# A change to a kernel

A Trainium2 kernel in raw Bass. Each change is traced through the code before it is run; then its result is given, and at the end why.

## The inputs

From the reference program:

~~~python
D_MODEL = 2048
BATCH = 1
SEQ = 512
DEPTH = 1
MIX_WIDTH = D_MODEL
ATTN_WIDTH = MIX_WIDTH // 2
LRU_WIDTH = MIX_WIDTH - ATTN_WIDTH
HEAD_DIM = 128
N_ATTN_HEADS = ATTN_WIDTH // HEAD_DIM
N_LRU_BLOCKS = 8
LRU_BLOCK = LRU_WIDTH // N_LRU_BLOCKS
CONV_WIDTH = 4
LRU_C = 8.0
Q_BLOCK = 128
D_FF = -(-8 * D_MODEL // (3 * 256)) * 256
IN_WIDTH = 3 * ATTN_WIDTH + 2 * LRU_WIDTH
RMS_EPS = 1e-6
kernel_name = "hymba_stickbreak_rglru_swiglu_sandwich"
_drawn_inputs = setup_inputs
def setup_inputs(seed: int = 0) -> dict:
    key = jax.random.key(seed)
    ks = jax.random.split(key, 20)
    f32 = jnp.float32
    def normal(k, shape, fan_in):
        return jax.random.normal(k, shape, f32) * (fan_in ** -0.5)
    def gain(k, shape):
        return 1.0 + 0.02 * jax.random.normal(k, shape, f32)
    def small(k, shape):
        return 0.01 * jax.random.normal(k, shape, f32)
    x = jax.random.normal(ks[0], (BATCH, SEQ, D_MODEL), f32)
    u = jax.random.uniform(ks[10], (DEPTH, LRU_WIDTH), f32, 0.9, 0.999)
    a0 = u ** (1.0 / LRU_C)
    lru_lambda = jnp.log(a0) - jnp.log1p(-a0)
    return {
        "x": x,
        "pre_mix_norm": gain(ks[1], (DEPTH, D_MODEL)),
        "post_mix_norm": gain(ks[2], (DEPTH, D_MODEL)),
        "pre_ffn_norm": gain(ks[3], (DEPTH, D_MODEL)),
        "post_ffn_norm": gain(ks[4], (DEPTH, D_MODEL)),
        "w_in": normal(ks[5], (DEPTH, D_MODEL, IN_WIDTH), D_MODEL),
        "conv_w": normal(ks[6], (DEPTH, CONV_WIDTH, LRU_WIDTH), CONV_WIDTH),
        "conv_b": small(ks[7], (DEPTH, LRU_WIDTH)),
        "w_rgate": normal(ks[8], (DEPTH, N_LRU_BLOCKS, LRU_BLOCK, LRU_BLOCK), LRU_BLOCK),
        "b_rgate": small(ks[9], (DEPTH, LRU_WIDTH)),
        "w_igate": normal(ks[11], (DEPTH, N_LRU_BLOCKS, LRU_BLOCK, LRU_BLOCK), LRU_BLOCK),
        "b_igate": small(ks[12], (DEPTH, LRU_WIDTH)),
        "lru_lambda": lru_lambda,
        "attn_out_norm": gain(ks[13], (DEPTH, ATTN_WIDTH)),
        "lru_out_norm": gain(ks[14], (DEPTH, LRU_WIDTH)),
        "w_out": normal(ks[15], (DEPTH, MIX_WIDTH, D_MODEL), MIX_WIDTH),
        "w_ffn_gate": normal(ks[16], (DEPTH, D_MODEL, D_FF), D_MODEL),
        "w_ffn_up": normal(ks[17], (DEPTH, D_MODEL, D_FF), D_MODEL),
        "w_ffn_down": normal(ks[18], (DEPTH, D_FF, D_MODEL), D_FF),
    }
def setup_inputs(seed=0):
    import zlib
    import numpy as np
    out = dict(_drawn_inputs(seed))
    spreads = {}
    factors = {'post_mix_norm': 3.351,
     'pre_ffn_norm': 3.552,
     'post_ffn_norm': 17.421,
     'b_rgate': 26.828,
     'b_igate': 8.0,
     'attn_out_norm': 15.42,
     'lru_out_norm': 16.86}
    for name, (base, spread) in spreads.items():
        noise = np.random.default_rng([zlib.crc32(name.encode()), seed]).standard_normal(out[name].shape)
        drawn = base * np.exp(spread * noise) if base else spread * noise
        out[name] = __import__('jax').numpy.asarray(drawn.astype(out[name].dtype))
    for name, factor in factors.items():
        out[name] = (out[name] * factor).astype(out[name].dtype)
    return out
~~~

## The kernel

This version passes the check below. Parts that the changes do not touch are left out, as marked.

~~~python
from contextlib import ExitStack
import concourse.bass as bass
from concourse import mybir
F32 = mybir.dt.float32
F32R = mybir.dt.float32r
ALU = mybir.AluOpType
ACT = mybir.ActivationFunctionType
AX_X = mybir.AxisListType.X
P = 128
HEADS = 8
PARAMS = 8
EPS = 1e-6
# ... lines 13 to 18 left out
        self.before, self.here = 0, 0
# ... lines 20 to 25 left out
        self.before, self.here = index * per_pass + (self.start - first * per_pass), 0
    def end(self, passes, per_pass):
        assert self.here == per_pass, (self.here, per_pass)
        self.before, self.here = self.start + passes * per_pass, 0
def decoder_layer(nc, x, col_gains, g_post_mix, g_post_ffn, w_in, lru_params, w_rgate,
                  w_igate, w_out, w_gate, w_up, w_down, out):
    SEQ, D = x.shape
    TB = SEQ // P
    KT = D // P
    W = D // HEADS // 2
    HALF = D // 2
    NC = 512
    NN = D // NC
    KC = NC // P
    CH = KC * NC
    GROUPS = w_gate.shape[1] // NC
    SCALE = float(W) ** -0.5
    assert W == P and CH == KT * P and SEQ == 512 and KT == 16
    C_OUT = 5 * HEADS
    C_FFN = C_OUT + NN * (KT // KC)
    C_LAST = C_FFN + 12 * GROUPS
    ROW = {0: (0, 512), 1: (512, 384), 2: (1024, 256), 3: (896, 128)}
    SC = 1280
    ctx = ExitStack()
    with ctx:
        def sb(name, shape, dt=F32, stack=ctx):
            return stack.enter_context(nc.sbuf_tensor(name, shape, dt))
        def sem(name):
            return ctx.enter_context(nc.semaphore(name))
        bank = [ctx.enter_context(nc.psum_tensor(f"bank{i}", [P, 512], F32)) for i in range(3)]
        scores3 = ctx.enter_context(nc.psum_tensor("scores3", [P, 3, 512], F32))
        bank += [scores3[:, i, :] for i in range(3)]
        bank += [ctx.enter_context(nc.psum_tensor(f"bank{i}", [P, 512], F32)) for i in (6, 7)]
        bank = [b[:, :] for b in bank]
        z_all = scores3[:, :, :].rearrange("p a b -> p (a b)")
        SET_A = [bank[i] for i in (0, 1, 2, 7)]
        SET_B = [bank[i] for i in (3, 4, 5, 6)]
        BABA, ABAB = [SET_B, SET_A] * 2, [SET_A, SET_B] * 2
# ... lines 64 to 69 stand in the diff
        act_hi = sb("act_hi", [P, KT, SEQ], F32R)
        act_lo = sb("act_lo", [P, KT, SEQ], F32R)
        ident = sb("ident", [P, P])
        ones = sb("ones", [P, P])
        gains = sb("gains", [P, 3, KT])
        in_gain, y_gain, ffn_gain = (gains[:, n, :] for n in range(3))
        stat = sb("stat", [P, 64])
        sums = stat[:, 0:4 * TB].rearrange("p (t n) -> p t n", n=4)
        total, mean_sq, root, rstd = (stat[:, 16 + 4 * n:20 + 4 * n] for n in range(4))
        half_mean, half_root, half_rstd = ([stat[:, 32 + 8 * n + 4 * w:36 + 8 * n + 4 * w] for w in range(2)]
                                           for n in range(3))
        with ExitStack() as head:
            x_in = sb("x_in", [P, TB, D], stack=head)
            square0 = sb("square0", [P, 2, NC], stack=head)
            diag0 = sb("diag0", [P, TB, P], stack=head)
        with ExitStack() as mix:
            sb("over_x_in", [P, TB, D], stack=mix)
            sb("over_square0", [P, 2, NC], stack=mix)
            sb("over_diag0", [P, TB, P], stack=mix)
            row_scale = sb("row_scale", [P, SEQ], stack=mix)
        with ExitStack() as mix:
            y_raw = sb("y_raw", [P, KT, SEQ], stack=mix)
            ssq = sb("ssq", [P, 2, SEQ], stack=mix)
            sq_t = sb("sq_t", [P, SEQ], stack=mix)
            sb("over_row_scale", [P, SEQ], stack=mix)
            prm_all = sb("prm_all", [P, HEADS, PARAMS + 2], stack=mix)
# ... lines 96 to 120 left out
            gelu_t = sb("gelu_t", [P, SEQ], stack=mix)
            ya_t = sb("ya_t", [P, SEQ], stack=mix)
        with ExitStack() as tail:
            mixed = sb("mixed", [P, TB, D], stack=tail)
            resid = sb("resid", [P, TB, D], stack=tail)
            square = sb("square", [P, NC], stack=tail)
            row_scale2 = sb("row_scale2", [P, SEQ], stack=tail)
            with ExitStack() as mid:
                gain1 = sb("gain1", [P, D], stack=mid)
# ... lines 130 to 134 left out
            with ExitStack() as end:
                sb("over_h_hi", [P, KC, SEQ], F32R, stack=end)
                sb("over_h_lo", [P, KC, SEQ], F32R, stack=end)
                gain3 = sb("gain3", [P, D], stack=end)
# ... lines 139 to 151 left out
        turned = sem("turned")
# ... lines 153 to 179 left out
        ya_stored = sem("ya_stored")
# ... lines 181 to 186 left out
        ri_ready = sem("ri_ready")
        ua_ready = sem("ua_ready")
        v2_ready = sem("v2_ready")
        mult_ready = sem("mult_ready")
        gelu_ready = sem("gelu_ready")
        yl_ready = sem("yl_ready")
# ... lines 193 to 198 stand in the diff
        mixed_squared = sem("mixed_squared")
        mixed_scaled = sem("mixed_scaled")
        last_out = sem("last_out")
        resid_loaded = sem("resid_loaded")
        gain1_loaded = sem("gain1_loaded")
        resid_ready = sem("resid_ready")
# ... lines 205 to 215 left out
        stored = sem("stored")
# ... lines 217 to 219 left out
        final_ready = [sem(f"final_ready{n}") for n in range(4)]
        block = ctx.enter_context(nc.Block())
        def rows(w, r0, c0):
            return w[bass.ds(r0, NC), bass.ds(c0, NC)].rearrange("(k p) n -> p k n", p=P)
# ... lines 224 to 226 left out
        def _(sp):
            def load(half, off, src, k):
                if not (isinstance(half, int) and 2 * half + off < 2):
                    sp.wait_ge(split_ready, 2 * half + off - 1)
                dst = w_raw[:, off % 2, :].rearrange("p (k n) -> p k n", k=k)
                sp.dma_start(dst, src).then_inc(raw_loaded[off % 2], 16)
            def load_gates(h, slot):
                for n, w in enumerate((w_rgate, w_igate)):
                    sp.dma_start(gate_w[:, slot, n, :], w[bass.ds(h, 1)].rearrange("a c d -> (a c) d"))\
                        .then_inc(gate_w_loaded[slot], 16)
            x_rows = x.rearrange("(t p) d -> p t d", p=P)
            sp.dma_start(gains[:, :, :], col_gains).then_inc(gains_loaded, 16)
            sp.dma_start(prm_all[:, :, 0:PARAMS], lru_params).then_inc(gains_loaded, 16)
            for q in range(4):
                if q == 2:
                    load(0, 0, lead(0), KT)
                cols = slice(q * NC, (q + 1) * NC)
                sp.dma_start(x_in[:, :, cols], x_rows[:, :, cols]).then_inc(x_loaded[q], 16)
# ... lines 245 to 247 left out
            def head_pair(half, h0, last):
                for u in range(2):
                    h = h0 + u
                    for j in range(5):
# ... lines 252 to 254 left out
                        elif not (last and u == 1):
                            load(half, off, lead((h + 1) * P + (j - 3) * HALF), KT)
                        else:
                            load(half, off, rows(w_out, FIRST_KC[j - 3] * NC, 0), KC)
                        if j == 2 and not (isinstance(h, int) and h in (0, HEADS - 1)):
                            sp.wait_ge(gates_ready, h)
                            load_gates(h + 1, (u + 1) % 2)
            head_pair(0, 0, False)
            with sp.Fori(1, HEADS // 2 - 1) as t:
                head_pair(5 * t, 2 * t, False)
            head_pair(5 * (HEADS // 2 - 1), HEADS - 2, True)
            for c in range(C_OUT + 2, C_FFN):
                n, kc = divmod(c - C_OUT, KC)
                load(c // 2, c % 2, rows(w_out, (FIRST_KC[kc] if n == 0 else kc) * NC, n * NC), KC)
                if c >= C_OUT + 6 and c < C_OUT + 10:
                    q = c - C_OUT - 6
                    if q == 0:
                        sp.wait_ge(rstd_ready, 2)
                        sp.dma_start(gain1[:, :], g_post_mix.partition_broadcast(P)).then_inc(gain1_loaded, 16)
                    sp.dma_start(resid[:, q, :], x_rows[:, q, :]).then_inc(resid_loaded, 16)
            def load_in(half, off, w, i):
                for kc in range(KC):
                    load(half, off + kc, rows(w, kc * NC, i * NC), KC)
            def load_down(half, off, i):
                for n in range(NN):
                    load(half, off + n, rows(w_down, i * NC, n * NC), KC)
            load_in(C_FFN // 2, 0, w_gate, 0)
            load_in(C_FFN // 2, 4, w_up, 0)
            with sp.Fori(1, GROUPS) as i:
                half = C_FFN // 2 - 2 + 6 * i
                load_in(half, 0, w_gate, i)
                load_down(half, 4, i - 1)
                load_in(half, 8, w_up, i)
            load_down((C_LAST - 4) // 2, 0, GROUPS - 1)
# ... lines 289 to 297 stand in the diff
                (lh, ll), (rh, rl) = lhs, rhs
                pe.matmul(ps, lh, rh, start=start, stop=False, skip_group_check=shared)
                pe.matmul(ps, lh, rl, start=False, stop=False, skip_group_check=shared)
                return pe.matmul(ps, ll, rh, start=False, stop=stop, skip_group_check=shared)
            def column_tile(half, off, ps, first=False, kts=range(KT), halfway=None):
                pe.wait_ge(split_ready, 2 * half + off + 1)
                for kt in kts:
                    if kt == KT // 2 and halfway is not None:
                        halfway()
                    if first:
                        pe.wait_ge(turned_lo, max(kt, 8) + 1)
                    cols = slice(kt * P, (kt + 1) * P)
                    mm = products(ps, (w_hi[:, off % 2, cols], w_lo[:, off % 2, cols]),
                                  (act_hi[:, kt, :], act_lo[:, kt, :]), kt == 0, kt == KT - 1)
                if kts[-1] == KT - 1:
                    mm.then_inc(chunk_used, 1)
            def turn(source, kt, bnk):
                for tb in range(TB):
                    mm = pe.transpose(bnk[:, tb * P:(tb + 1) * P], source[:, tb, kt * P:(kt + 1) * P],
                                      ident[:, :])
                mm.then_inc(turned, 1)
            pe.wait_ge(consts_ready, 1)
            for kt in range(KT):
                if kt % 4 == 0:
                    pe.wait_ge(x_loaded[kt // 4], 16)
                if kt >= 8:
                    pe.wait_ge(turned_lo, kt - 7)
                if kt == 12:
                    column_tile(0, 0, bank[0], True, range(KT // 2))
                turn(x_in, kt, bank[kt % 8])
# ... lines 328 to 333 left out
            def scores(h):
                pe.wait_ge(q_ready, h + 1)
                pe.wait_ge(k_ready, h + 1)
                for b, (o, n) in ROW.items():
                    mm = products(z_all[:, o:o + n], (diag(k_hi, b), diag(k_lo, b)),
                                  (q_hi[:, SEQ - n:SEQ], q_lo[:, SEQ - n:SEQ]), b < 3, False, True)
                mm.then_inc(scores_ready, 1)
            def turn_v(h):
# ... lines 342 to 344 left out
                for b in range(TB):
                    mm = pe.transpose(diag(bank[6], b), diag(vT, b), ident[:, :])
                mm.then_inc(v_turned, 1)
            def suffix(h):
                pe.wait_ge(stick_ready, h + 1)
                for kb, (o, n) in ROW.items():
                    for jb in range(kb, TB):
                        at, m = ROW[jb]
                        for part in (soft_hi, soft_lo):
                            mm = pe.matmul(z_all[:, o + n - m:o + n], (tri_neg if jb == kb else ones_neg)[:, :],
                                           part[:, at:at + m], start=False, stop=part is soft_lo,
                                           skip_group_check=True)
                mm.then_inc(logw_ready, 1)
            def attend(h):
                pe.wait_ge(v_ready, h + 1)
                pe.wait_ge(weight_lo_ready, h + 1)
                for b, (o, n) in ROW.items():
                    mm = products(bank[6][:, SEQ - n:SEQ], (diag(v_hi, b), diag(v_lo, b)),
                                  (soft_hi[:, o:o + n], soft_lo[:, o:o + n]), b == 0, b == TB - 1, True)
                mm.then_inc(av_ready, 1)
            def gates(h, turn_no, slot, banks=GATE_BANKS):
                pe.wait_ge(xc_ready, h + 1)
                pe.wait_ge(gate_w_loaded[slot], 32 * turn_no)
                for n in range(2):
                    mm = pe.matmul(bank[banks[n]], gate_w[:, slot, n, :], xc[:, :], start=True, stop=True)
                mm.then_inc(gates_ready, 1)
            def head_of(half, h0, t, u, last=False):
                h, off = h0 + u, 5 * u
                first = isinstance(h, int) and h == 0
                if not first:
                    pe.wait_ge(x_out, h)
                column_tile(half, off + 1, bank[1],
                            halfway=(lambda: across(0, diag0, bank[7])) if first else None)
                pe.wait_ge(q_out, h + 1)
                column_tile(half, off + 2, bank[0])
                if not first:
                    pe.wait_ge(ri_ready, 2 * h)
                scores(h)
                pe.wait_ge(k_out, h + 1)
                column_tile(half, off + 3, bank[1])
                turn_v(h)
                if not first:
                    pe.wait_ge(g_out, h)
                column_tile(half, off + 4, bank[2])
                if last:
                    pe.wait_ge(x_out, h + 1)
                    gates(h, t + 1, u, LAST_GATE_BANKS)
                suffix(h)
                if not last:
                    pe.wait_ge(v_out, h + 1)
                    column_tile(half, off + 5, bank[0])
                    attend(h)
                    gates(h, t + 1, u)
            column_tile(0, 0, bank[0], True, range(KT // 2, KT))
            pe.wait_ge(consts_ready, 2)
            head_of(0, 0, 0, 0)
            head_of(0, 0, 0, 1)
            with pe.Fori(1, HEADS // 2 - 1) as t:
                head_of(5 * t, 2 * t, t, 0)
                head_of(5 * t, 2 * t, t, 1)
            t = HEADS // 2 - 1
            head_of(5 * t, 2 * t, t, 0)
            head_of(5 * t, 2 * t, t, 1, True)
            def row_blocks(half, off, lhs, k0, banks, start, stop, free=None, inputs=None, sem_each=None):
                pe.wait_ge(split_ready, 2 * half + off + 1)
                for tb in range(TB):
                    if free is not None:
                        free(tb)
                    for k in range(KC):
                        if inputs is not None and tb == 0:
                            inputs(k)
                        toks = slice(tb * P, (tb + 1) * P)
                        cols = slice(k * NC, (k + 1) * NC)
                        mm = products(banks[tb], (lhs[0][:, k0 + k, toks], lhs[1][:, k0 + k, toks]),
                                      (w_hi[:, off % 2, cols], w_lo[:, off % 2, cols]),
                                      start and k == 0, stop and k == KC - 1)
                    if sem_each is not None:
                        mm.then_inc(sem_each, 1)
# ... lines 423 to 429 stand in the diff
                mm.then_inc(ssq_ready, 1)
            def free_first(tb, c):
                if c == 0:
                    if tb == 1:
                        pe.wait_ge(ri_ready, 2 * HEADS)
                    if tb == 2:
                        pe.wait_ge(g_out, HEADS)
                elif c == 1:
                    if tb == 3:
                        pe.wait_ge(ya_ready, HEADS)
# ... lines 440 to 446 left out
            for n in range(NN):
                for j in range(KC):
                    c = C_OUT + KC * n + j
                    kc = FIRST_KC[j] if n == 0 else j
                    def free(tb, n=n, kc=kc, c=c):
                        if c - C_OUT in (0, 1, KC):
                            free_first(tb, c - C_OUT)
                        elif kc % 2 == 0:
                            pe.wait_ge(mix_a if kc == 0 else mix_b, TB * (n - 1) + tb + 1)
# ... lines 456 to 458 left out
                    row_blocks(c // 2, c % 2, (act_hi, act_lo), KC * kc, SET_A if kc < 2 else SET_B,
                               kc % 2 == 0, kc % 2 == 1, free, inputs, last_out if c == C_FFN - 1 else None)
                    if j == 0 and n == 0:
                        attend(HEADS - 1)
            def into_ffn(half, off, banks, kcs, early=False):
                for kc in kcs:
                    pe.wait_ge(split_ready, 2 * half + off + kc + 1)
                    slot = (off + kc) % 2
                    for f in range(KC):
                        for k in range(KC):
                            at = k * NC + f * P
                            mm = products(banks[f], (w_hi[:, slot, at:at + P], w_lo[:, slot, at:at + P]),
                                          (act_hi[:, KC * kc + k, :], act_lo[:, KC * kc + k, :]),
                                          kc == k == 0, kc == k == KC - 1)
                        if early and kc == KC - 1 and f < KC - 1:
                            mm.then_inc(early_tile, 1)
                    mm.then_inc(chunk_used, 1)
            def turn_quarter(q):
                for k in range(4):
                    kt = 4 * q + k
                    pe.wait_ge(resid_ready, TB * (q + 1))
                    if q >= 1:
# ... lines 481 to 488 stand in the diff
                if kc == 0:
                    pe.wait_ge(mix_a, TB * NN)
                into_ffn(F, 0, SET_A, [kc])
                if kc < 2:
                    turn_quarter(kc + 2)
                if kc == 2:
                    pe.wait_ge(turned_lo, 2 * KT)
                    across(1, diag2, SET_B[0])
            pe.wait_ge(row_scale_ready, 1)
            into_ffn(F, 4, SET_B, range(KC), True)
            def down(half, off, i, sets, free, is_last=False):
                for n in range(NN):
                    free(n)
                    row_blocks(half, off + n, (h_hi, h_lo), 0, sets[n], True, True,
                               inputs=(lambda k: pe.wait_ge(h_lo_ready, KC * i + k + 1)) if n == 0 else None,
                               sem_each=last_out if is_last and n == NN - 1 else None)
            def group(half, i, first=False):
                if first:
                    pe.wait_ge(gate_scaled, KC)
                else:
                    pe.wait_ge(down_out, TB * NN * (i - 1))
                into_ffn(half, 0, SET_A, range(KC))
                def free(n):
# ... lines 512 to 515 left out
                    if n >= 2:
                        pe.wait_ge(down_out, TB * NN * (i - 1) + TB * (n - 1))
                down(half, 4, i - 1, BABA, free)
                pe.wait_ge(down_out, TB * NN * (i - 1) + TB * 3)
                into_ffn(half, 8, SET_B, range(KC), True)
# ... lines 521 to 523 left out
            def free(n):
                if n == 0:
                    pe.wait_ge(down_out, TB * NN * (GROUPS - 1))
                if n == 1:
                    pe.wait_ge(h_made, KC * GROUPS)
                if n >= 2:
                    pe.wait_ge(down_out, TB * NN * (GROUPS - 1) + TB * (n - 1))
# ... lines 531 to 540 left out
        def y_source(ft):
            return gelu_t[:, :] if ft == KT - 1 else y_raw[:, ft, :]
        @block.scalar
        def _(act):
            step = Steps(act, act_steps)
            def high(half, off, kc=None, in_ffn=False):
# ... lines 547 to 553 left out
                for k in range(KC):
                    cols, row = slice(k * NC, (k + 1) * NC), KC * kc + k
                    ins = nc.scalar.activation(w_hi[:, off % 2, cols], w_raw[:, off % 2, cols], ACT.Copy,
                                               scale=ffn_gain[:, row:row + 1])
                ins.then_inc(hi_ready, 1)
            def copy_high(dst, src, done, **scale):
                nc.scalar.activation(dst, src, ACT.Copy, **scale).then_inc(done, 1)
            def take_root(n):
                act.wait_ge(mean_ready, n)
                nc.scalar.activation(root, mean_sq, ACT.Sqrt).then_inc(root_ready, 1)
            act.wait_ge(gains_loaded, 32)
            lam = prm_all[:, :, PARAMS - 1]
            pos, neg = prm_all[:, :, PARAMS], prm_all[:, :, PARAMS + 1]
            step(nc.scalar.activation(pos, lam, ACT.Abs))
# ... lines 568 to 583 stand in the diff
            copy_high(ones_neg[:, :], made[:, 1, :], coef_ready)
            def q_high(h):
                if not (isinstance(h, int) and h == 0):
                    act.wait_ge(scores_ready, h)
                act.wait_ge(q_out, h + 1)
                copy_high(q_hi[:, :], qk_t[:, :], q_hi_ready)
            def y_high(n):
                ft = Y_ORDER[n]
                if ft == KT - 1:
                    act.wait_ge(yl_ready, HEADS)
                else:
                    act.wait_ge(ya_stored if ft < HEADS else yl_stored, ft % HEADS + 1)
                copy_high(act_hi[:, ft, :], y_source(ft), y_hi, scale=y_gain[:, ft:ft + 1])
# ... lines 597 to 603 left out
            def decay(h, u, last):
                act.wait_ge(ri_ready, 2 * h + 2)
                nc.scalar.activation(u_t[:, :], r_t[:, :], ACT.Tanh, scale=prm[:, u, 8:9]).then_inc(ua_ready, 1)
                nc.scalar.activation(a_t[:, :], r_t[:, :], ACT.Exp, scale=prm[:, u, 9:10]).then_inc(ua_ready, 1)
                if last:
# ... lines 609 to 612 left out
            def head_of(half, h0, u, last=False):
                h, off = h0 + u, 5 * u
                first = isinstance(h, int) and h == 0
                high(half, off + 3)
                act.wait_ge(k_out, h + 1)
                if not first:
                    act.wait_ge(scores_ready, h)
                copy_high(k_hi[:, :], qk_t[:, :], k_hi_ready)
                high(half, off + 4)
                act.wait_ge(scores_ready, h + 1)
                if not first:
                    act.wait_ge(weight_lo_ready, h)
                step(nc.scalar.activation(soft[:, :], z_all[:, 0:SC], ACT.Abs))
                step(nc.scalar.activation(soft[:, :], soft[:, :], ACT.Exp, scale=-1.0))
                nc.scalar.activation(soft[:, :], soft[:, :], ACT.Ln, bias=1.0).then_inc(smooth_ready, 1)
                act.wait_ge(v_turned, h + 1)
                if not first:
                    act.wait_ge(av_ready, h)
                copy_high(v_hi[:, :], bank[6], v_hi_ready)
                high(half, off + 5)
                act.wait_ge(soft_ready, h + 1)
                copy_high(soft_hi[:, :], soft[:, :], stick_hi_ready)
                if last:
                    until_used(act, half, off + 4)
                    for n in range(KC):
                        y_high(n)
                    gate_values(h, u, LAST_GATE_BANKS)
                high(half, off + 6)
                act.wait_ge(logd_ready, h + 1)
                nc.scalar.activation(soft[:, :], z_all[:, 0:SC], ACT.Exp).then_inc(weight_ready, 1)
                act.wait_ge(weight_ready, h + 1)
                copy_high(soft_hi[:, :], soft[:, :], weight_hi_ready)
                act.wait_ge(g_out, h + 1)
                nc.scalar.activation(gelu_t[:, :], gelu_t[:, :], ACT.Gelu_apprx_tanh).then_inc(gelu_ready, 1)
                if not last:
                    high(half, off + 7)
                    q_high(h + 1)
                    gate_values(h, u)
                else:
                    for n in range(KC, 2 * KC):
                        y_high(n)
                    high(half, off + 7)
                    for n in range(2 * KC, 3 * KC):
                        y_high(n)
                decay(h, u, last)
            q_high(0)
            high(0, 2)
            head_of(0, 0, 0)
            head_of(0, 0, 1)
            with act.Fori(1, HEADS // 2 - 1) as t:
                step.loop(t, 1, 2 * PER_HEAD)
                head_of(5 * t, 2 * t, 0)
                head_of(5 * t, 2 * t, 1)
            step.end(HEADS // 2 - 2, 2 * PER_HEAD)
            t = HEADS // 2 - 1
            head_of(5 * t, 2 * t, 0)
            head_of(5 * t, 2 * t, 1, True)
            def half_roots(which):
                act.wait_ge(mean_ready, which + 2)
                nc.scalar.activation(half_root[which], half_mean[which], ACT.Sqrt).then_inc(root_ready, 1)
            def square_of(tb, n, made_before, before, source=None):
# ... lines 674 to 676 left out
                if source is None:
                    source = mixed[:, tb, n * NC:(n + 1) * NC]
                nc.scalar.activation(square[:, :], source, ACT.Square,
                                     accum_out=sums[:, tb, n:n + 1]).then_inc(mixed_squared, 1)
            def root_of(tb, before):
                act.wait_ge(mixed_squared, before + TB * (NN - 1) + tb + 1)
                nc.scalar.activation(root[:, tb:tb + 1], sums[:, tb, NN - 1:NN], ACT.Sqrt, scale=1.0 / D,
# ... lines 684 to 688 left out
            for c in range(C_OUT + 2, C_FFN):
# ... lines 690 to 692 left out
                if j == (3 if n == 0 else 2):
# ... lines 694 to 696 left out
                    for tb in range(TB):
                        nc.scalar.activation(mixed[:, tb, n * NC:(n + 1) * NC], SET_A[tb], ACT.Copy,
                                             scale=half_rstd[0][:, tb:tb + 1]).then_inc(mix_a, 1)
                if n == 1 and j == 0:
                    half_roots(1)
                if n >= 1 and j == 1:
                    for tb in range(TB):
                        square_of(tb, n - 1, (mix_b, TB * (n - 1) + tb + 1), 0)
            act.wait_ge(mean_ready, 4)
            for tb in range(TB):
                square_of(tb, NN - 1, (mix_b, TB * (NN - 1) + tb + 1), 0)
                root_of(tb, 0)
            high(F, 1, 1)
            def turned_high(q):
                for kt in range(4 * q, 4 * q + 4):
                    act.wait_ge(turned, KT + kt + 1)
                    copy_high(act_hi[:, kt, :], SET_B[kt % 4], turned_hi)
# ... lines 714 to 717 left out
            act.wait_ge(resid_ready, TB * 4)
            for tb in range(TB):
                nc.scalar.activation(mixed[:, tb, :], resid[:, tb, :], ACT.Square,
                                     accum_out=total[:, tb:tb + 1]).then_inc(squared, 1)
# ... lines 722 to 739 left out
            def group(half, i, last=False):
                for c in range(12):
                    nxt = c + 1
                    kc = nxt % 4 if nxt < 4 or nxt >= 8 else None
                    if nxt == 12:
                        kc = None if last else 0
# ... lines 746 to 753 left out
            before = TB * NN * (GROUPS - 1)
            for n in range(NN):
                if n < NN - 1:
                    high(half, 13 + n)
                for tb in range(TB):
                    square_of(tb, n, (down_out, before + TB * n + tb + 1), TB * NN,
                              last_cols[:, tb, :] if n == NN - 1 else None)
                    if n == NN - 1:
                        act.wait_ge(mean_ready, 6)
                        root_of(tb, TB * NN)
        @block.vector
        def _(dve):
            step = Steps(dve, dve_steps)
            SUB = ALU.subtract
            def low(half, off, kc=None):
# ... lines 769 to 774 left out
                for k in range(KC):
                    cols, row = slice(k * NC, (k + 1) * NC), KC * kc + k
                    ins = nc.vector.scalar_tensor_tensor(
                        out=w_lo[:, s, cols], in0=w_raw[:, s, cols], scalar=ffn_gain[:, row:row + 1],
                        in1=w_hi[:, s, cols].bitcast(F32), op0=ALU.mult, op1=SUB)
                ins.then_inc(split_ready, 1)
            def rest(dst, src, high_part, done):
                nc.vector.tensor_tensor(dst, src, high_part.bitcast(F32), SUB).then_inc(done, 1)
            def mean(dst, src, n):
                nc.vector.tensor_scalar(dst, src, 1.0 / n, EPS, ALU.mult, ALU.add).then_inc(mean_ready, 1)
            def diagonal(diag, n):
                dve.wait_ge(root_ready, n)
                step(nc.vector.reciprocal(rstd, root))
                for tb in range(TB):
# ... lines 789 to 794 stand in the diff
                dve.wait_ge(turned_hi, kt + 1)
                nc.vector.scalar_tensor_tensor(out=act_lo[:, kt, :], in0=bank[kt % 8],
                                               scalar=in_gain[:, kt:kt + 1],
                                               in1=act_hi[:, kt, :].bitcast(F32),
# ... lines 799 to 811 stand in the diff
            diagonal(diag0, 1)
            dve.wait_ge(row_sums, 1)
            step(nc.vector.tensor_copy(row_scale[:, :], bank[7]))
            def scaled_out(dst, bnk, done):
                nc.vector.tensor_tensor(dst, bnk, row_scale[:, :], ALU.mult).then_inc(done, 1)
            def q_scaled(half, off):
                until_used(dve, half, off)
                nc.vector.scalar_tensor_tensor(out=qk_t[:, :], in0=bank[0], scalar=SCALE,
                                               in1=row_scale[:, :], op0=ALU.mult, op1=ALU.mult)\
# ... lines 821 to 824 left out
            def y_low(n):
                ft = Y_ORDER[n]
                dve.wait_ge(y_hi, n + 1)
                nc.vector.scalar_tensor_tensor(out=act_lo[:, ft, :], in0=y_source(ft),
                                               scalar=y_gain[:, ft:ft + 1],
                                               in1=act_hi[:, ft, :].bitcast(F32),
                                               op0=ALU.mult, op1=SUB).then_inc(y_lo, 1)
            def half_mean_of(which, bnk):
                dve.wait_ge(ssq_ready, which + 1)
                mean(half_mean[which], bnk[:, 0:TB], HALF)
            def half_scale(which):
                dve.wait_ge(root_ready, which + 2)
                nc.vector.reciprocal(half_rstd[which], half_root[which]).then_inc(rstd_ready, 1)
# ... lines 838 to 840 left out
            step(nc.vector.tensor_tensor(pos, pos, neg, ALU.add))
            step(nc.vector.tensor_scalar(pos, pos, LRU_C, None, ALU.mult))
            nc.vector.tensor_scalar(neg, pos, -1.0, None, ALU.mult).then_inc(coef_ready, 1)
# ... lines 844 to 848 left out
            def on_diagonal(t):
                return (t[:, 0:2 * NC].rearrange("p (b t) -> p b t", b=2)[:, :, 0:P],
                        t[:, ROW[3][0]:ROW[3][0] + 2 * P].rearrange("p (b t) -> p b t", b=2))
            later2, never2 = (t[:, :].unsqueeze(1).broadcast_to([P, 2, P]) for t in (later, never))
            def head_of(half, h0, u, last=False):
# ... lines 854 to 868 left out
                step(nc.vector.scalar_tensor_tensor(out=soft[:, :], in0=z_all[:, 0:SC], scalar=0.0,
                                                    in1=soft[:, :], op0=ALU.max, op1=ALU.add))
                for two in on_diagonal(soft):
                    ins = nc.vector.tensor_tensor(two, two, later2, ALU.mult)
# ... lines 873 to 882 left out
                step(nc.vector.tensor_scalar(xc[:, :], xs[:, 0:SEQ], pr[:, 0:1], pr[:, 4:5],
                                             ALU.mult, ALU.add))
                for k in range(1, CONV):
                    ins = nc.vector.scalar_tensor_tensor(out=xc[:, :], in0=xs[:, k:k + SEQ],
                                                         scalar=pr[:, k:k + 1], in1=xc[:, :],
                                                         op0=ALU.mult, op1=ALU.add)
# ... lines 889 to 893 left out
                if not first:
                    dve.wait_ge(yl_stored, h)
                scaled_out(gelu_t[:, :], bank[2], g_out)
                if last:
# ... lines 898 to 901 left out
                for two in on_diagonal(z_all):
                    ins = nc.vector.tensor_tensor(two, two, never2, ALU.add)
# ... lines 904 to 906 left out
                if not last:
# ... lines 908 to 916 left out
                if not first:
                    dve.wait_ge(ya_stored, h)
                nc.vector.tensor_copy(ya_t[:, :], bank[6]).then_inc(ya_ready, 1)
                if last:
# ... lines 921 to 924 left out
                step(nc.vector.tensor_scalar(d_t[:, :], u_t[:, :], 1.0, None, ALU.add))
                step(nc.vector.reciprocal(d_t[:, :], d_t[:, :]))
                nc.vector.scalar_tensor_tensor(out=d_t[:, :], in0=u_t[:, :], scalar=2.0, in1=d_t[:, :],
                                               op0=ALU.mult, op1=ALU.mult).then_inc(v2_ready, 1)
                step(nc.vector.tensor_tensor(i_t[:, :], i_t[:, :], xc[:, :], ALU.mult))
                dve.wait_ge(mult_ready, h + 1)
                step(nc.vector.tensor_tensor(i_t[:, :], i_t[:, :], d_t[:, :], ALU.mult))
                step(nc.vector.tensor_tensor_scan(u_t[:, :], a_t[:, :], i_t[:, :], 0.0, ALU.mult, ALU.add))
                dve.wait_ge(gelu_ready, h + 1)
                nc.vector.tensor_tensor(gelu_t[:, :], u_t[:, :], gelu_t[:, :], ALU.mult).then_inc(yl_ready, 1)
            head_of(0, 0, 0)
            head_of(0, 0, 1)
            with dve.Fori(1, HEADS // 2 - 1) as t:
                step.loop(t, 1, 2 * PER_HEAD)
                head_of(5 * t, 2 * t, 0)
                head_of(5 * t, 2 * t, 1)
# ... lines 941 to 943 left out
            head_of(5 * t, 2 * t, 1, True)
            def mean_but_last(count):
                dve.wait_ge(mixed_squared, count)
                step(nc.vector.reduce_sum(total, sums[:, :, 0:NN - 1], AX_X))
                mean(mean_sq, total, D)
            def add_lru(n, tb):
                cols = slice(n * NC, (n + 1) * NC)
                dve.wait_ge(mix_a, TB * n + tb + 1)
                nc.vector.scalar_tensor_tensor(out=mixed[:, tb, cols], in0=SET_B[tb],
                                               scalar=half_rstd[1][:, tb:tb + 1], in1=mixed[:, tb, cols],
                                               op0=ALU.mult, op1=ALU.add).then_inc(mix_b, 1)
# ... lines 955 to 959 left out
            for c in range(C_OUT + 2, C_FFN):
# ... lines 961 to 971 left out
                if c == C_FFN - 2:
                    mean_but_last(TB * (NN - 1))
            def part_rstd(tbs):
                dve.wait_ge(root_ready, 3 + tbs.stop)
                step(nc.vector.reciprocal(rstd[:, tbs], root[:, tbs]))
            def add_mixed(q, tbs=range(TB)):
                cols = slice(q * NC, (q + 1) * NC)
                dve.wait_ge(mixed_scaled, TB * (q + 1))
                for tb in tbs:
                    nc.vector.scalar_tensor_tensor(out=resid[:, tb, cols], in0=mixed[:, tb, cols],
                                                   scalar=rstd[:, tb:tb + 1], in1=resid[:, tb, cols],
                                                   op0=ALU.mult, op1=ALU.add).then_inc(resid_ready, 1)
            dve.wait_ge(resid_loaded, 16 * TB)
            for tb in range(TB):
                dve.wait_ge(last_out, tb + 1)
                add_lru(NN - 1, tb)
                if tb == 2:
                    part_rstd(slice(0, 2))
                    add_mixed(0, range(2))
            part_rstd(slice(2, 4))
            add_mixed(0, range(2, TB))
            add_mixed(1)
            def turned_rest(q):
                for kt in range(4 * q, 4 * q + 4):
                    dve.wait_ge(turned_hi, KT + kt + 1)
                    rest(act_lo[:, kt, :], SET_B[kt % 4], act_hi[:, kt, :], turned_lo)
# ... lines 998 to 1005 left out
            mean(mean_sq, total, D)
# ... lines 1007 to 1010 left out
            nc.vector.tensor_copy(row_scale2[:, :], SET_B[0]).then_inc(row_scale_ready, 1)
            def gate_out(i, half, off):
                until_used(dve, half, off, True)
                for f in range(KC):
                    nc.vector.tensor_tensor(h_raw[:, f, :], SET_A[f], row_scale2[:, :], ALU.mult)\
                        .then_inc(gate_scaled, 1)
            def h_make(i, half, off):
                dve.wait_ge(silu_scaled, KC * (i + 1))
                for f in range(KC):
# ... lines 1020 to 1023 left out
                    nc.vector.tensor_tensor(h_raw[:, f, :], SET_B[f], h_raw[:, f, :], ALU.mult)\
# ... lines 1025 to 1027 left out
            def add_down(half, off, n, banks, first=False):
                until_used(dve, half, off, True)
                for tb in range(TB):
                    to = mixed[:, tb, n * NC:(n + 1) * NC]
                    if first:
                        nc.vector.tensor_copy(to, banks[tb]).then_inc(down_out, 1)
                    else:
                        nc.vector.tensor_tensor(to, banks[tb], to, ALU.add).then_inc(down_out, 1)
# ... lines 1036 to 1043 left out
            def group(half, i, first=False, last=False):
                for c in range(12):
                    nxt = c + 1
                    kc = nxt % 4 if nxt < 4 or nxt >= 8 else None
                    if nxt == 12:
                        kc = None if last else 0
# ... lines 1050 to 1060 left out
            for n in range(NN - 1):
                low(half, 13 + n)
                add_down(half, 12 + n, n, ABAB[n])
            def last_sum(tb):
                dve.wait_ge(last_out, TB + tb + 1)
                nc.vector.tensor_tensor(last_cols[:, tb, :], ABAB[NN - 1][tb],
                                        mixed[:, tb, (NN - 1) * NC:NN * NC], ALU.add).then_inc(down_out, 1)
            def last_rstd(tb):
                dve.wait_ge(root_ready, 9 + tb)
                nc.vector.reciprocal(rstd[:, tb:tb + 1], root[:, tb:tb + 1]).then_inc(rstd_ready, 1)
            def add_resid(tb):
# ... lines 1072 to 1080 stand in the diff
            for tb in (2, 3):
                cols = slice((NN - 2) * NC, (NN - 1) * NC)
                nc.vector.tensor_tensor(mixed[:, tb, cols], mixed[:, tb, cols], gain3[:, cols], ALU.mult)\
                    .then_inc(cols_scaled, 1)
            last_sum(1)
            last_rstd(0)
# ... lines 1087 to 1096 left out
        def _(pool):
            step = Steps(pool, pool_steps)
            step(nc.gpsimd.memset(ident[:, :], 0.0))
            step(nc.gpsimd.memset(ones[:, :], 1.0))
            nc.gpsimd.affine_select(out=ident[:, :], in_=ident[:, :], compare_op=ALU.not_equal, fill=1.0,
# ... lines 1102 to 1106 left out
                                         base=0, pattern=[[-1, P]], channel_multiplier=1))
            step(nc.gpsimd.affine_select(out=later[:, :], in_=later[:, :], compare_op=ALU.is_gt,
                                         fill=0.0, base=0, pattern=[[1, P]], channel_multiplier=-1))
            nc.gpsimd.affine_select(out=never[:, :], in_=never[:, :], compare_op=ALU.is_gt,
                                    fill=NEVER, base=0, pattern=[[1, P]], channel_multiplier=-1)\
                .then_inc(consts_ready, 1)
# ... lines 1113 to 1132 stand in the diff
            params(1, 1)
            with pool.Fori(0, HEADS // 2 - 1) as t:
                step.loop(t, 0, 8)
                head_of(2 * t, 0, True)
# ... lines 1137 to 1143 stand in the diff
                        cols = slice(n * NC, (n + 1) * NC)
                        pool.wait_ge(mixed_squared, before + TB * n + tb + 1)
                        nc.gpsimd.tensor_tensor(mixed[:, tb, cols], mixed[:, tb, cols], gain[:, cols],
                                                ALU.mult).then_inc(mixed_scaled, 1)
            pool.wait_ge(gain1_loaded, 16)
            scale_parts(gain1, 0, NN)
            pool.wait_ge(row_scale_ready, 1)
            def scale_silu(i):
                for f in range(KC):
                    pool.wait_ge(silu_ready, KC * i + f + 1)
                    nc.gpsimd.tensor_tensor(h_raw[:, f, :], h_raw[:, f, :], row_scale2[:, :], ALU.mult)\
# ... lines 1155 to 1158 left out
            scale_parts(gain3, TB * NN, NN - 1)
            for tb in range(TB):
                pool.wait_ge(down_out, TB * NN * GROUPS - TB + tb + 1)
                nc.gpsimd.tensor_tensor(mixed[:, tb, (NN - 1) * NC:NN * NC], last_cols[:, tb, :],
                                        gain3[:, (NN - 1) * NC:NN * NC], ALU.mult).then_inc(last_scaled, 1)
def kernel(x, pre_mix_norm, post_mix_norm, pre_ffn_norm, post_ffn_norm, w_in, conv_w, conv_b,
# ... lines 1165 to 1174 left out
    arrays = {
# ... lines 1176 to 1180 left out
        "lru_params": params.reshape(PARAMS, HEADS, P).transpose(2, 1, 0),
# ... lines 1182 to 1196 left out
~~~

## The check

Each version is built for the chip and then run in the instruction-level simulator with its race detector on. The run must end, and the outputs must be finite and agree with the reference within bounds. A version can fail by a data race, a semaphore race, a deadlock, NaN or inf, wrong values, a read of memory that it has not written, or a refusal by the build. The simulator fills memory that was never written with NaN and refuses most reads of bytes that still belong to an earlier tile.

## Change 1, to the kernel above

~~~diff
--- before.py
+++ after.py
@@ -64,6 +64,8 @@
         FIRST_KC = (0, 2, 1, 3)
         Y_ORDER = [KC * kc + k for kc in FIRST_KC for k in range(KC)]
         GATE_BANKS, LAST_GATE_BANKS = (3, 4), (7, 1)
+        whole, halves = [slice(0, D)], [slice(0, D // 2), slice(D // 2, D)]
+        OUT_COLS = [halves, whole, whole, halves]
         w_raw = sb("w_raw", [P, 2, CH])
         w_hi = sb("w_hi", [P, 2, CH], F32R)
         w_lo = sb("w_lo", [P, 2, CH], F32R)
@@ -193,6 +195,7 @@
         yl_stored = sem("yl_stored")
         y_hi = sem("y_hi")
         y_lo = sem("y_lo")
+        ssq_made = sem("ssq_made")
         ssq_ready = sem("ssq_ready")
         mix_a = sem("mix_a")
         mix_b = sem("mix_b")
@@ -289,9 +292,10 @@
             sp.wait_ge(h_lo_ready, KC * GROUPS)
             sp.dma_start(gain3[:, :], g_post_ffn.partition_broadcast(P)).then_inc(gain3_loaded, 16)
             for tb in range(TB):
-                sp.wait_ge(final_ready[tb], 1)
-                sp.dma_start(out[tb * P:(tb + 1) * P, :], mixed[:, tb, :]).then_inc(stored, 16)
-            sp.wait_ge(stored, 16 * TB)
+                for n, cols in enumerate(OUT_COLS[tb]):
+                    sp.wait_ge(final_ready[tb], n + 1)
+                    sp.dma_start(out[tb * P:(tb + 1) * P, cols], mixed[:, tb, cols]).then_inc(stored, 16)
+            sp.wait_ge(stored, 16 * sum(len(parts) for parts in OUT_COLS))
         @block.tensor
         def _(pe):
             def products(ps, lhs, rhs, start, stop, shared=False):
@@ -423,7 +427,7 @@
                 if sem_each is None:
                     mm.then_inc(chunk_used, 1)
             def token_sums(which, bnk):
-                pe.wait_ge((ya_stored, yl_stored)[which], HEADS)
+                pe.wait_ge(ssq_made, which + 1)
                 for tb in range(TB):
                     mm = pe.matmul(bnk[:, tb:tb + 1], ssq[:, which, tb * P:(tb + 1) * P], ones[:, 0:1],
                                    start=(tb == 0), stop=(tb == TB - 1), skip_group_check=True)
@@ -481,8 +485,15 @@
                         pe.wait_ge(turned_lo, KT + kt - 3)
                     turn(resid, kt, SET_B[k])
             F = C_FFN // 2
-            pe.wait_ge(mix_b, TB * NN)
-            turn_quarter(0)
+            for tb in range(TB):
+                pe.wait_ge(resid_ready, tb + 1)
+                for k in range(4):
+                    if k == 3 and tb == 0:
+                        pe.wait_ge(mix_b, TB * NN)
+                    mm = pe.transpose(SET_B[k][:, tb * P:(tb + 1) * P], resid[:, tb, k * P:(k + 1) * P],
+                                      ident[:, :])
+                    if tb == TB - 1:
+                        mm.then_inc(turned, 1)
             turn_quarter(1)
             for kc in range(KC):
                 pe.wait_ge(turned_lo, KT + 4 * kc + 4)
@@ -568,16 +579,20 @@
             step(nc.scalar.activation(pos, pos, ACT.Exp, scale=-1.0))
             step(nc.scalar.activation(pos, pos, ACT.Ln, bias=1.0))
             nc.scalar.activation(neg, lam, ACT.Relu, scale=-1.0).then_inc(coef_ready, 1)
+            def square_input(q):
+                for tb in range(2):
+                    step(nc.scalar.activation(square0[:, 0, :], x_in[:, tb, q * NC:(q + 1) * NC], ACT.Square,
+                                              accum_out=sums[:, tb, q:q + 1]))
             for kt in range(KT):
                 act.wait_ge(turned, kt + 1)
                 copy_high(act_hi[:, kt, :], bank[kt % 8], turned_hi, scale=in_gain[:, kt:kt + 1])
                 if kt == 7:
                     high(0, 0)
+                if kt == 11:
+                    for q in range(3):
+                        square_input(q)
             high(0, 1)
-            for q in range(4):
-                for tb in range(2):
-                    step(nc.scalar.activation(square0[:, 0, :], x_in[:, tb, q * NC:(q + 1) * NC], ACT.Square,
-                                              accum_out=sums[:, tb, q:q + 1]))
+            square_input(3)
             take_root(1)
             act.wait_ge(consts_ready, 2)
             copy_high(tri_neg[:, :], made[:, 0, :], coef_ready)
@@ -789,6 +804,12 @@
                     ins = nc.vector.tensor_scalar(diag[:, tb, :], ident[:, :], rstd[:, tb:tb + 1], None,
                                                   ALU.mult)
                 ins.then_inc(diag_ready, 1)
+            def square_input(q):
+                for tb in range(2, TB):
+                    part = x_in[:, tb, q * NC:(q + 1) * NC]
+                    step(nc.vector.tensor_tensor_reduce(out=square0[:, 1, :], in0=part, in1=part, scale=1.0,
+                                                        scalar=0.0, op0=ALU.mult, op1=ALU.add,
+                                                        accum_out=sums[:, tb, q:q + 1]))
             dve.wait_ge(consts_ready, 1)
             dve.wait_ge(gains_loaded, 32)
             for kt in range(KT):
@@ -799,13 +820,11 @@
                                                op0=ALU.mult, op1=SUB).then_inc(turned_lo, 1)
                 if kt == 7:
                     low(0, 0)
+                if kt == 11:
+                    for q in range(3):
+                        square_input(q)
             low(0, 1)
-            for q in range(4):
-                for tb in range(2, TB):
-                    part = x_in[:, tb, q * NC:(q + 1) * NC]
-                    step(nc.vector.tensor_tensor_reduce(out=square0[:, 1, :], in0=part, in1=part, scale=1.0,
-                                                        scalar=0.0, op0=ALU.mult, op1=ALU.add,
-                                                        accum_out=sums[:, tb, q:q + 1]))
+            square_input(3)
             dve.wait_ge(act_steps, 11)
             step(nc.vector.reduce_sum(total, sums, AX_X))
             mean(mean_sq, total, D)
@@ -1072,9 +1091,10 @@
                 dve.wait_ge(rstd_ready, 3 + tb)
                 dve.wait_ge(cols_scaled, 2)
                 dve.wait_ge(last_scaled, tb + 1)
-                nc.vector.scalar_tensor_tensor(out=mixed[:, tb, :], in0=mixed[:, tb, :],
-                                               scalar=rstd[:, tb:tb + 1], in1=resid[:, tb, :],
-                                               op0=ALU.mult, op1=ALU.add).then_inc(final_ready[tb], 1)
+                for cols in OUT_COLS[tb]:
+                    nc.vector.scalar_tensor_tensor(out=mixed[:, tb, cols], in0=mixed[:, tb, cols],
+                                                   scalar=rstd[:, tb:tb + 1], in1=resid[:, tb, cols],
+                                                   op0=ALU.mult, op1=ALU.add).then_inc(final_ready[tb], 1)
             last_sum(0)
             mean_but_last(2 * TB * NN - TB)
             dve.wait_ge(gain3_loaded, 16)
@@ -1113,20 +1133,24 @@
             pool.wait_ge(row_sums, 1)
             step(nc.gpsimd.memset(ssq[:, :, :], 0.0))
             pool.wait_ge(coef_ready, 4)
-            def store(h, which, src, done):
+            def store(h, which, src, done, last):
                 at = y_raw[:, bass.ds(h + HEADS * which, 1), :].rearrange("p a n -> p (a n)")
-                step(nc.gpsimd.tensor_copy(at, src))
                 step(nc.gpsimd.tensor_tensor(sq_t[:, :], src, src, ALU.mult))
-                nc.gpsimd.tensor_tensor(ssq[:, which, :], ssq[:, which, :], sq_t[:, :], ALU.add)\
-                    .then_inc(done, 1)
+                add = nc.gpsimd.tensor_tensor(ssq[:, which, :], ssq[:, which, :], sq_t[:, :], ALU.add)
+                if last:
+                    add.then_inc(ssq_made, 1)
+                    pool.wait_ge(ssq_made, which + 1)
+                else:
+                    step(add)
+                nc.gpsimd.tensor_copy(at, src).then_inc(done, 1)
             def params(h, u):
                 nc.gpsimd.tensor_copy(prm[:, u, :], prm_all[:, bass.ds(h, 1), :]
                                       .rearrange("p a n -> p (a n)")).then_inc(params_ready, 1)
-            def head_of(h, u, more):
+            def head_of(h, u, more, last=False):
                 pool.wait_ge(ya_ready, h + 1)
-                store(h, 0, ya_t[:, :], ya_stored)
+                store(h, 0, ya_t[:, :], ya_stored, last)
                 pool.wait_ge(yl_ready, h + 1)
-                store(h, 1, gelu_t[:, :], yl_stored)
+                store(h, 1, gelu_t[:, :], yl_stored, last)
                 if more:
                     params(h + 2, u)
             params(0, 0)
@@ -1137,7 +1161,7 @@
                 head_of(2 * t + 1, 1, True)
             step.end(HEADS // 2 - 1, 8)
             head_of(HEADS - 2, 0, False)
-            head_of(HEADS - 1, 1, False)
+            head_of(HEADS - 1, 1, False, True)
             def scale_parts(gain, before, parts):
                 for n in range(parts):
                     for tb in range(TB if before == 0 or n < NN - 2 else 2):
~~~

### Trace

**Step 1, inventory.**
- `OUT_COLS`: column slices, `[halves, whole, whole, halves]`.
- New semaphore `ssq_made`.
- sp: output DMAs split, waiting `final_ready[tb] >= n + 1`; the total on `stored` changes.
- pe: `token_sums` waits `ssq_made` in place of `ya_stored`/`yl_stored` at HEADS.
- pe: first turned quarter reordered to tb-outer over SET_B, waiting `resid_ready >= tb + 1`, with `mix_b` at k == 3.
- act and dve: `square_input(q)`, q = 0..2 moved to kt == 11, q = 3 after `high/low(0, 1)`; `square0`, `sums`.
- dve: `add_resid` loops over `OUT_COLS`.
- pool: `store` reordered to square, add, copy; `last` flag; `ssq_made` increments.

**Step 2, output split.** tb 0 and tb 3 give two parts, tb 1 and tb 2 one: 6 DMAs, so the wait is 96 = 16 * 6. For tb 0, DVE increments `final_ready[0]` to 1 after columns 0..1023 and to 2 after 1024..2047; sp waits 1, then 2. The first DMA reads columns 0..1023 while DVE writes the other half, so the bytes are disjoint. The operands keep one shape. This is closed by `sp.wait_ge(final_ready[tb], n + 1)`.

**Step 3, early squares, data.** Is x loaded for q = 2 at kt 11? ACT has passed `act.wait_ge(turned, 12)`; PE waited `x_loaded[2]` at kt 8 before those transposes. DVE passed `turned_hi >= 12`, which follows the same chain. For q = 3, `turned` is 16 and kt 12 waited `x_loaded[3]`. The columns of `sums` are distinct: ACT writes tb 0, 1 and DVE tb 2, 3. ACT uses `square0[:, 0]` and DVE `square0[:, 1]`, and each instruction is stepped.

**Step 4, early squares, counts and cycles.** ACT steps: 3 for `pos`, then 6, then 2, so 11 as `dve.wait_ge(act_steps, 11)` needs. DVE still has 8 square steps before `reduce_sum`. Can the delay of turned tile 13 form a cycle? PE at kt 12 needs split 1 and `turned_lo` from 9 upward (8 k tiles all use max = 9), all earlier than the squares. The squares need only x quarters 0..2. No cycle.

**Step 5, pool step count.** Per store: square stepped, add stepped, copy carries `done`. Two stores by two heads by two steps gives 8 per pass, matching `step.loop(t, 0, 8)` and `step.end(HEADS // 2 - 1, 8)`. In the final head the two adds use `ssq_made` instead; this is after `end`, where no per-pass assertion is printed.

**Step 6, hazards inside `store`.** `sq_t` is written, waited for, read by the add, waited for, then rewritten. `ssq` is read and written by adds, each waited for. For the last head, `pool.wait_ge(ssq_made, which + 1)` gives 1 then 2. A middle store, h = 3: the copy from `ya_t` ends with `ya_stored` = 4, and DVE waits `ya_stored >= 4` before writing head 4's `ya_t`; the square read finished earlier. `gelu_t` has the same cover for h up to 6, through `dve.wait_ge(yl_stored, h)` in the next head.

**Step 7, the early transposes.** For q = 0, tb = 0: PE waits `resid_ready >= 1`. That comes from `add_mixed(0, range(2))`, issued at tb == 2 after `add_lru(NN - 1, 0..2)`, with the stepped reciprocal of `part_rstd` between. VectorE is strict FIFO, so reads of SET_B[0], [1], [2] precede it. SET_B[3] is still to be read by `add_lru(NN - 1, 3)`; `if k == 3 and tb == 0: pe.wait_ge(mix_b, TB * NN)` covers 16. Could this deadlock? All `last_out` increments of chunk `C_FFN - 1` precede these waits on PE, and `root_of(0)`, `root_of(1)` need only mix_b 13 and 14. For tb 2 and 3, resid_ready 3 and 4 follow after add_lru 3. `turned` gets four increments, in k order, on the tb 3 transposes, and ACT reads bank k after its increment. Transposes fill disjoint columns of four banks and accumulate nothing. Clean.

**Step 8, the removed waits.** `token_sums` used to wait `ya_stored >= 8` and `yl_stored >= 8`. The new wait covers `ssq`: both adds of head 7 finish before ssq_made is 1 and 2. What else did the old waits order? Previously `done` was on the last instruction of the store, after the copy. Now the copy follows the increment of `ssq_made`.
For which = 0: `ya_stored` 8 is still awaited by ACT, in `y_high` for ft = 7 (`ft % HEADS + 1` = 8).
For which = 1: `y_high` with ft = 15 takes `act.wait_ge(yl_ready, HEADS)` and reads `gelu_t`. DVE waits `yl_stored` only up to h = 7. No printed line now awaits `yl_stored >= 8`.

**Step 9, is that last copy's destination reused?** It writes `y_raw[:, 15, :]`. `y_raw` is first in the mix stack, 32 KiB from the common base; slot 15 is bytes 30720..32767. `mixed` is first in `tail`, from the same base as both stacks are opened after the earlier ones close. `mixed[:, 3, 1536:2048]` starts at 3 * 8192 + 1536 * 4 = 30720. The same bytes exactly. The writer there is ACT: `nc.scalar.activation(mixed[:, tb, n * NC:(n + 1) * NC], SET_A[tb], ACT.Copy, ...)` at n = 3, tb = 3.

**Step 10, any other chain from the copy to that write?** ACT's inputs: PE's chunks and matmuls, and `half_rstd[0]` through DVE from `ssq_ready`. PE's link to pool is `ssq_made` 2, incremented before the copy is issued. `y_hi`/`y_lo` for ft 15 come through `yl_ready`. Pool's later increments, `mixed_scaled`, are awaited by DVE's `add_mixed`, after the n = 3 write. `gain1` and `resid` DMAs wait `rstd_ready >= 2`, which also reaches back only to `ssq_made`. Before the change the chain was yl_stored 8, token_sums(1), ssq_ready 2, root, rstd; the copy was inside it. Two engines thus write the same bytes with nothing ordering them. The Trainium skill's overview says engines run in parallel and synchronize only through semaphores. In time the copy would normally end long before, so values would likely be right. The last read of `gelu_t` loses the chain from `yl_stored` 8 too; its offset is in left-out lines.
Lines 690 to 692 and 694 to 696, before ACT's write, are left out; none of the printed lines supplies the edge.

**Step 11, weighing.** The output split, squares and early transposes close. The reordered `store` leaves the copy of head 7's LRU output unordered with the later write of `mixed[:, 3, 1536:2048]`. A detector working from semaphore order should report it whatever the timing. The forecast is a data race, with the residual doubt lying in the unseen lines and in how much the detector keeps of a long-finished access.

Verdict before the run: it fails with a data race (chance of passing: 27 in 100).

### Result

The version failed with a data race.

~~~text
RaceCondition: Single-core race (core 0)
WRITE(mixed) without proper synchronization with prior op WRITE(y_raw) which is Pool instruction #74, but this WRITE is only synchronized with Pool instructions through #73.
Prior Instruction I-7549 :  PL TensorCopy wait:S[ssq_made]>=2 out=[dt.float32@y_raw_set+7680:[[8192, 128], [1, 512]]] in=[dt.float32@gelu_t_set:[[512, 128], [1, 512]]]  update:S[yl_stored]++1
Current Instruction I-5760 : ACT Activation out=[dt.float32@mixed_set+7680:[[8192, 128], [1, 512]]] in=[dt.float32@bank7_set:[[512, 128], [1, 512]], 0, dt.float32@stat_set+51:[[64, 128], [1, 1]], 0] func=ActivationFunctionType.Copy  update:S[mix_a]++1
~~~

## Trying a fix

Steps 8 to 10 found this. Pool #74 is head 7's TensorCopy into y_raw element 7680, incrementing yl_stored. ssq_made vouches only through #73. ACT I-5760 writes mixed element 7680. half_mean_of can restore the edge before mean_ready, for both stores, leaving token_sums early.

~~~diff
--- before.py
+++ after.py
@@ -851,4 +851,5 @@
             def half_mean_of(which, bnk):
                 dve.wait_ge(ssq_ready, which + 1)
+                dve.wait_ge((ya_stored, yl_stored)[which], HEADS)
                 mean(half_mean[which], bnk[:, 0:TB], HALF)
             def half_scale(which):
~~~

With yl_stored at 8 before mean_ready 3, ACT's half_roots(1) precedes its n = 3 write of mixed, and rstd_ready 2 covers the gain1 and resid loads. No count or space changes. Pool needs nothing from DVE between ssq_made and the copy, so no cycle arises. A fault in the early transposes or in unseen lines, hidden so far, is the remaining risk. Chance of passing: 87 in 100.

The patched version passed the check.

The run confirms that one line in `half_mean_of` closes the reported race; the patched version was not run on a chip. It cures the fault: the copy's completion again precedes `mean_ready`. `token_sums` keeps its earlier start, but each half's mean now waits for its copy. The `ya_stored` half is more order than needed, since ACT's `y_high` already awaits 8. The calls of `half_mean_of` stand in left-out lines, so that its second call comes before `mean_ready` 3 is read from the wait in `half_roots` and borne out by the run, not by a printed call.

## Why change 1 failed

The deciding rule comes from the Trainium skill's overview and the message: engines are ordered only by semaphores, and an increment on a compute instruction covers its engine's compute instructions up to its own. Before the change, `token_sums` waited for `yl_stored` at HEADS, and `done` sat on the last instruction of `store`, so the chain to ACT included the copy.

On a chip the order is equally missing. The copy is issued many matmuls before ACT's write, so corruption is unlikely; not run.

The trace in hindsight. The forecast of a data race was right. Step 8 decided it by asking what else the removed `yl_stored` wait ordered; steps 9 and 10 fixed the bytes and the missing chain.

Recounted: 6 output DMAs give 96, ACT has 3 + 8 = 11 steps, and Pool has 8 per pass.

Steps 8 and 10 rested partly on left-out lines. The message settles that none of them supplies the edge. The copy's late read of `gelu_t`, named in step 10, is not reported by the message. In the patched version that read too ends before `mean_ready` reaches 3.

To carry over. When a consumer's wait moves to a semaphore incremented earlier in the producer's sequence, list the instructions now after that increment. For the bytes that each one writes or reads, including those that a later buffer reuses, check that some other chain still orders the later conflicting accesses.
